# A change to a kernel

A Trainium2 kernel in raw Bass. Each change is traced through the code before it is run; then its result is given, and at the end why.

## The inputs

From the reference program:

~~~python
D_MODEL = 1024
BATCH = 1
SEQ = 256
DEPTH = 2
DEC_BATCH = 8
DEC_SEQ = 8
PAST_LEN = 2048
PAGE_SIZE = 128
MIX_WIDTH = D_MODEL
A_WIDTH = MIX_WIDTH // 2
B_WIDTH = MIX_WIDTH - A_WIDTH
CHUNK_A = 128
A_HEADS = 4
A_HEAD_DIM = A_WIDTH // A_HEADS
B_EXPAND = 128
B_HEADS = B_WIDTH // B_EXPAND
B_DK = B_EXPAND
B_DV = B_WIDTH // B_HEADS
B_QK = B_HEADS * B_DK
CHUNK_B = 64
IN_COLS = 2 * A_WIDTH + 2 * B_QK + 2 * B_WIDTH
SPLITS = [A_WIDTH, 2 * A_WIDTH, 2 * A_WIDTH + B_QK, 2 * A_WIDTH + 2 * B_QK, 2 * A_WIDTH + 2 * B_QK + B_WIDTH]
D_FF = 2816
N_EXPERTS = 8
TOP_K = 2
N_DENSE = (DEPTH + 1) // 2
N_MOE = DEPTH // 2
ALPHA = (2.0 * DEPTH) ** 0.25
BETA = (8.0 * DEPTH) ** -0.25
LN_EPS = 1e-5
RMS_EPS = 1e-6
kernel_name = "hymba_gmlp_hgrn2_deepnorm_adaln_moe_step"
_drawn_inputs = setup_inputs
def setup_inputs(seed: int = 0) -> dict:
    key = jax.random.key(seed)
    ks = jax.random.split(key, 32)
    def nrm(k, shape, scale):
        return jax.random.normal(k, shape, jnp.float32) * scale
    d = D_MODEL
    gate_offset = jnp.concatenate([jnp.zeros((2 * d,), jnp.float32), jnp.ones((d,), jnp.float32),
                                   jnp.zeros((2 * d,), jnp.float32), jnp.ones((d,), jnp.float32)])
    return {
        'x_prompt': nrm(ks[0], (BATCH, SEQ, d), 1.0),
        'x_sample': nrm(ks[1], (DEC_BATCH, DEC_SEQ, d), 1.0),
        'state_hgrn': nrm(ks[2], (DEPTH, DEC_BATCH, B_HEADS, B_DK, B_DV), 0.5),
        'c_prompt': nrm(ks[3], (BATCH, d), 1.0),
        'c_sample': nrm(ks[4], (DEC_BATCH, d), 1.0),
        'w_ada': nrm(ks[5], (DEPTH, d, 6 * d), 0.2 * d ** -0.5),
        'b_ada': nrm(ks[6], (DEPTH, 6 * d), 0.02) + gate_offset,
        'w_in': nrm(ks[7], (DEPTH, d, IN_COLS), d ** -0.5),
        'w_out': nrm(ks[8], (DEPTH, MIX_WIDTH, d), BETA * MIX_WIDTH ** -0.5),
        'a_ln_w': 1.0 + nrm(ks[9], (DEPTH, A_WIDTH), 0.02),
        'a_ln_b': nrm(ks[10], (DEPTH, A_WIDTH), 0.02),
        'a_ws': nrm(ks[11], (DEPTH, A_HEADS, CHUNK_A, CHUNK_A), CHUNK_A ** -0.5),
        'a_bs': 1.0 + nrm(ks[12], (DEPTH, A_HEADS, CHUNK_A), 0.02),
        'lb_logits': nrm(ks[13], (DEPTH, B_QK), 0.5),
        'b_norm_w': 1.0 + nrm(ks[14], (DEPTH, B_DV), 0.02),
        'ln1_w': 1.0 + nrm(ks[15], (DEPTH, d), 0.02),
        'ln1_b': nrm(ks[16], (DEPTH, d), 0.02),
        'ln2_w': 1.0 + nrm(ks[17], (DEPTH, d), 0.02),
        'ln2_b': nrm(ks[18], (DEPTH, d), 0.02),
        'w_ff_gate': nrm(ks[19], (N_DENSE, d, D_FF), d ** -0.5),
        'w_ff_up': nrm(ks[20], (N_DENSE, d, D_FF), d ** -0.5),
        'w_ff_down': nrm(ks[21], (N_DENSE, D_FF, d), BETA * D_FF ** -0.5),
        'w_router': nrm(ks[22], (N_MOE, d, N_EXPERTS), d ** -0.5),
        'e_gate': nrm(ks[23], (N_MOE, N_EXPERTS, d, D_FF), d ** -0.5),
        'e_up': nrm(ks[24], (N_MOE, N_EXPERTS, d, D_FF), d ** -0.5),
        'e_down': nrm(ks[25], (N_MOE, N_EXPERTS, D_FF, d), BETA * D_FF ** -0.5),
    }
def setup_inputs(seed=0):
    import zlib
    import numpy as np
    out = dict(_drawn_inputs(seed))
    spreads = {}
    factors = {'a_ln_w': 8.018, 'a_ln_b': 8.204, 'a_bs': 4.836, 'b_norm_w': 6.038}
    for name, (base, spread) in spreads.items():
        noise = np.random.default_rng([zlib.crc32(name.encode()), seed]).standard_normal(out[name].shape)
        drawn = base * np.exp(spread * noise) if base else spread * noise
        out[name] = __import__('jax').numpy.asarray(drawn.astype(out[name].dtype))
    for name, factor in factors.items():
        out[name] = (out[name] * factor).astype(out[name].dtype)
    return out
~~~

## The kernel

This version passes the check below. Parts that the changes do not touch are left out, as marked.

~~~python
from contextlib import ExitStack
import concourse.bass as bass
from concourse import mybir
ALU = mybir.AluOpType
ACT = mybir.ActivationFunctionType
AX = mybir.AxisListType
F32 = mybir.dt.float32
F32R = mybir.dt.float32r
I32 = mybir.dt.int32
P = 128
class Signal:
    def __init__(self, sem, per=1, base=0):
        self.sem, self.per, self.base = sem, per, base
    def at(self, turn, i=0):
        return turn * self.per + (self.base + i + 1)
def hybrid_trunk(nc, x_prompt, x_sample, state_hgrn, c_prompt, c_sample, w_ada, b_ada, w_in, w_out,
# ... lines 17 to 19 left out
    D = x_prompt.shape[2]
    TP = x_prompt.shape[1]
    NB, DS = x_sample.shape[0], x_sample.shape[1]
    TS = NB * DS
    T = TP + TS
    DEPTH = w_ada.shape[0]
    KD = D // P
    H = a_ws.shape[1]
    AW = H * P
    NE = w_router.shape[2]
# ... lines 30 to 33 left out
    NC = 1 + NB
    TILES = [(0, P), (P, P), (TP, TS)]
    NT = len(TILES)
# ... lines 37 to 42 left out
    WIN_ORDER = [6, 7, 4, 5, 8, 9, 2, 3, 0, 1, 10, 11]
# ... lines 44 to 108 left out
    with ExitStack() as ctx:
        def sb(name, shape, dt=F32, c=ctx):
            return c.enter_context(nc.sbuf_tensor(name, shape, dt))
        def signal(name, per=1, base=0):
            return Signal(ctx.enter_context(nc.semaphore(name)), per, base)
# ... lines 114 to 116 left out
        xT = sb("xT", [P, KD, T])
        ident = sb("ident", [P, P])
        ones = sb("ones", [P, P])
        before = sb("before", [P, P])
# ... lines 121 to 132 left out
        lnA = sb("lnA", [P, DEPTH, 4 * KD])
# ... lines 134 to 137 left out
        w_rt = sb("w_rt", [P, KD, NE])
# ... lines 139 to 154 left out
            S = sb("S", [P, H, T], c=c1)
# ... lines 156 to 175 left out
        with ExitStack() as c2:
            accT = sb("accT", [P, KD, T], c=c2)
            tok_hi = sb("tok_hi", [P, NT, D], F32R, c=c2)
            tok_lo = sb("tok_lo", [P, NT - 1, D], F32R, c=c2)
# ... lines 180 to 182 left out
            G = sb("G", [P, NT, NE, P], F32R, c=c2)
            y_hi = sb("y_hi", [P, D], F32R, c=c2)
            y_lo = sb("y_lo", [P, D], F32R, c=c2)
            sil2 = sb("sil", [P, 2, 512], c=c2)
            aa2 = sb("aa", [P, 2, 512], c=c2)
            sil, aa = (a[:].rearrange("p c n -> p (c n)")[:, 0:2 * T] for a in (sil2, aa2))
            lg = sb("lg", [P, 8, NT, NE], c=c2)
            cmp = sb("cmp", [P, 2, NT, NE, NE], c=c2)
# ... lines 191 to 196 stand in the diff
            with ExitStack() as c4:
                xg1 = [sb("xg1_hi", [P, KD, 2 * P], F32R, c=c4), sb("xg1_lo", [P, KD, 2 * P], F32R, c=c4)]
            dT_hi, dT_lo = ([a[:, 0:2 * T].rearrange("p (j t) -> p j t", t=T) for a in pair]
                            for pair in ((y_hi, tok_hi[:, 0, :]), (y_lo, tok_hi[:, 1, :])))
        with ExitStack() as c3:
            xtok = sb("xtok", [P, NT, D], c=c3)
            crow = sb("crow", [NC, D], c=c3)
            vrow = sb("vrow", [NV, DEPTH, P], c=c3)
            lt = sb("lt", [P, 8, H], c=c3)
        mixer.close()
        with ExitStack() as c5:
# ... lines 208 to 210 left out
            GT = sb("GT", [P, T], F32R, c=c5)
        xg_hi, xg_lo = ([a[i] for a in (xg0, xg1)] for i in range(2))
        bank = [ctx.enter_context(nc.psum_tensor(f"bank{i}", [P, 512], F32)) for i in range(8)]
# ... lines 214 to 233 left out
        hp_ready = signal("hp_ready", 8)
        hs_ready = signal("hs_ready", 8)
# ... lines 236 to 296 left out
        x_ready = signal("x_ready", 2)
# ... lines 298 to 302 left out
        a_lo = signal("a_lo")
        d_mm = signal("d_mm", KD)
# ... lines 305 to 310 stand in the diff
        pos_mm = signal("pos_mm")
        rounds_ready = signal("rounds_ready")
        h2_T = signal("h2_T")
        h2_hi = signal("h2_hi")
        h2_lo = signal("h2_lo")
        G_ready = signal("G_ready", 2)
        posm_moved = signal("posm_moved")
        NF = KD // 2
        gx_mm = signal("gx_mm", NE // 2 * NF)
        xg_hi_ready = signal("xg_hi_ready", NE // 2 * NF)
        xg_lo_ready = signal("xg_lo_ready", NE // 2 * NF)
# ... lines 322 to 329 left out
        GT_mm = signal("GT_mm", NE)
        GT_read = signal("GT_read", NE)
        wsl_ready = signal("wsl_ready", NE)
        sc_mm = signal("sc_mm", NE * KD)
        sc_read = signal("sc_read", NE * KD, base=1)
# ... lines 335 to 418 left out
        def _(pool):
            count = [0]
            def link(ins):
                count[0] += 1
                ins.then_inc(pool_link.sem, 1)
                pool.wait_ge(pool_link.sem, count[0])
# ... lines 425 to 429 left out
            for g in range(4):
                ins = pool.affine_select(out=pick[:], in_=pick[:], compare_op=ALU.not_equal, fill=1.0, base=-32 * g,
# ... lines 432 to 502 left out
            pool.wait_ge(sp_out.sem, 16 * DEPTH)
            pool.wait_ge(cv_out.sem, 32 * DEPTH)
            for h in range(H):
                pool.wait_ge(st_out[h].sem, 16 * DEPTH)
            pool.wait_ge(x_ready.sem, x_ready.at(DEPTH - 1, 0))
            pool.memset(accT[:], 0.0).then_inc(sc_read.sem, 1)
# ... lines 509 to 523 left out
                return u_mm.sem, u_mm.at(c, 1)
            return d_mm.sem, d_mm.at(c, KD - 1)
# ... lines 526 to 533 stand in the diff
            return (bank[1], bank[2]) if i else (bank[7], bank[6])
        @block.tensor
        def _(pe):
# ... lines 537 to 584 left out
            def win_first(l):
                parts_ = [(split_chunk(("win", l, WIN_ORDER[w])), w, m) for w in range(2) for m in range(2)]
                for kk in range(KD):
                    if kk % 2 == 0:
                        pe.wait_ge(h_lo.sem, h_lo.at(l, kk // 2))
                    for (wh, wl), w, m in parts_:
                        cols = slice(m * P, (m + 1) * P)
# ... lines 592 to 598 left out
            def win(l, w):
                wh, wl = split_chunk(("win", l, WIN_ORDER[w]))
                tok = WIN_ORDER[w] // 2 in (1, 4)
                for m in range(NT if tok else 2):
                    pe.wait_ge(proj_read.sem, n_proj[0] - 1)
                    b = proj_bank(n_proj[0])
                    for kk in range(KD):
# ... lines 606 to 609 left out
                        else:
                            cols = slice(m * P, (m + 1) * P)
# ... lines 612 to 669 left out
            for l in range(DEPTH):
# ... lines 671 to 757 left out
                def half_out(j, a):
                    wh, wl = split_chunk(("wout", l, j // 2))
                    cols = slice(j % 2 * P, (j % 2 + 1) * P)
# ... lines 761 to 791 left out
                if l == 0:
                    first = [(split_chunk((kind, 0, 0)), b0 + m, done) for kind, b0, done in (("gate", 1, g_mm), ("up", 3, u_mm))
                             for m in range(2)]
                    for kk in range(KD):
                        if kk % 2 == 0:
                            pe.wait_ge(h_lo.sem, h_lo.at(0, 4 + kk // 2))
                        for n, ((wh, wl), b, done) in enumerate(first):
                            cols = slice(n % 2 * P, (n % 2 + 1) * P)
# ... lines 800 to 829 left out
                                                kk == 0, kk == KD - 1)
                            last.then_inc(done.sem, 1)
# ... lines 832 to 846 stand in the diff
                    for u in range(t):
                        pe.matmul(bank[6][:, t * NE:(t + 1) * NE], ones[:], sel[:, u, :], start=(u == 0), stop=False)
                    for r0, r1, _ in rows_of[t]:
                        pe.matmul(bank[6][r0:r1, t * NE:(t + 1) * NE], before[0:n, 0:r1 - r0], sel[0:n, t, :],
                                  start=(t == 0), stop=True)
                for t, t0, n in VTILES:
# ... lines 853 to 882 stand in the diff
                    for i, (part, t) in enumerate(rows):
                        last = pe.matmul(b[:, 2 * P * j:2 * P * (j + 1)], part[:, t, kk * P:(kk + 1) * P],
                                         G[:, t, 2 * p:2 * p + 2, :].rearrange("p e s -> p (e s)"),
# ... lines 886 to 891 left out
            def gate_up(rd, e, kind, b, part):
# ... lines 893 to 899 left out
                if (kind, b, part) == ("gate", 0, 0) and e % 2 == 0:
                    pe.wait_ge(xg_lo_ready.sem, xg_lo_ready.at(rd, NF * (e // 2) + NF - 1))
# ... lines 902 to 917 left out
            def down(rd, e, b, part):
# ... lines 919 to 923 left out
                for j in range(2):
                    kt = 2 * part + j
                    for half in range(2):
                        cols = slice(512 * half, 512 * half + 512)
                        last = split_mm(bank[5 + half][:, :], aT_hi[:, kt, :], aT_lo[:, kt, :], wh[:, j, cols], wl[:, j, cols],
                                        b == 0 and kt == 0, b == NEB - 1 and kt == EB[b][1] // P - 1, w_moves=True)
                last.then_inc(w_used.sem, 1)
            def token_map(rd, e):
                if e:
# ... lines 933 to 943 stand in the diff
                if m == 0:
                    pe.wait_ge(GT_read.sem, GT_read.at(rd, e))
                    pe.wait_ge(wsl_ready.sem, wsl_ready.at(rd, e))
                    if e % 2 and e < NE - 1:
                        pe.wait_ge(xg_lo_ready.sem, xg_lo_ready.at(rd, NF * (e + 1) // 2 + NF - 1))
                elif e < NE - 1 or m >= 5:
                    pe.wait_ge(sc_read.sem, sc_read.at(rd, KD * e + m - (1 if e < NE - 1 else 5)))
# ... lines 951 to 954 left out
                pe.matmul(b[:, 0:T], y_hi[:, m * P:(m + 1) * P], GT[:], start=True, stop=False)
# ... lines 956 to 961 stand in the diff
                    odd = e % 2 and e < NE - 1
# ... lines 963 to 1028 left out
        def _(act):
            links = [0]
            def link(ins):
                links[0] += 1
                ins.then_inc(act_link.sem, 1)
                act.wait_ge(act_link.sem, links[0])
            done = [0]
            def make_hi(upto):
                while done[0] <= min(upto, NSPLIT - 1):
# ... lines 1038 to 1041 left out
                    act.activation(w_hi[:, i % SPL, :], slot, ACT.Copy).then_inc(hi_ready.sem, 1)
                    done[0] += 1
            def ada_rows(i):
# ... lines 1045 to 1047 left out
                act.activation(nmean[:, 0:CW], bank[ada_bank(i)][:, 0:CW], ACT.Copy).then_inc(ada_row.sem, 1)
            def squares(l, i, m):
                if m == 0:
                    act.wait_ge(sh_mm.sem, sh_mm.at(l, i))
                    act.activation(lnx[:, 2, :], sum_banks(i)[0][:, 0:T], ACT.Copy, scale=1.0 / P).then_inc(sh_ready.sem, 1)
# ... lines 1053 to 1056 left out
                act.activation(lnx[:, m % 2, :], xT[:, m, :], ACT.Square).then_inc(sq_ready.sem, 1)
            def deviation(l, i):
                act.wait_ge(sum_mm.sem, sum_mm.at(l, i))
                a = sum_banks(i)[0][:, 0:T]
                act.activation(lnx[:, 3, :], a, ACT.Copy, scale=1.0 / D).then_inc(md_ready.sem, 1)
# ... lines 1062 to 1067 stand in the diff
                    if (l, i) == (0, 0):
                        act.wait_ge(mod_read.sem, mod_read.at(0, 0))
# ... lines 1070 to 1076 left out
                    for kk in (2 * a, 2 * a + 1):
                        last = act.activation(out[:, kk, 0:TP], xT[:, kk, 0:TP], ACT.Identity, scale=modT[:, sc + kk, 0:1],
                                              bias=modT[:, sh + kk, 0:1])
                    last.then_inc(hp_ready.sem, 1)
                    if (l, i) != (DEPTH - 1, 1):
                        ks = slice(2 * a, 2 * a + 2)
# ... lines 1083 to 1088 stand in the diff
                    act.wait_ge(raw_in[s].sem, rd * (16 * NR // RAW) + 16 * (RAW_USES[s] + i // RAW + 1))
                    if i >= SPL:
                        act.wait_ge(w_used.sem, w_used.at(rd, i - SPL))
                    act.activation(w_hi[:, (NSPLIT + i) % SPL, :], raw[:, s, :], ACT.Copy).then_inc(hi_ready.sem, 1)
# ... lines 1093 to 1102 left out
            for l in range(DEPTH):
                modulated(l, 0, hmix)
                base = split_index[("win", l, WIN_ORDER[0])]
                for w in range(NWIN):
                    make_hi(min(base + w + 2, base + NWIN - 1))
                    what, half = WIN_ORDER[w] // 2, WIN_ORDER[w] % 2
# ... lines 1109 to 1194 left out
                if l == 0:
                    at = {key: split_index[(key[0], 0, key[1])] for key in FFN_ORDER}
                    make_hi(at[("gate", 1)])
                    for c in range(NFC):
# ... lines 1199 to 1207 left out
                        act.activation(dT_hi[c % 2].rearrange("p j t -> p (j t)"), aa[:, :], ACT.Copy).then_inc(a_hi.sem, 1)
                        make_hi(at[("down", c)])
                    make_hi(at[("down", NFC - 1)] + 2)
# ... lines 1211 to 1225 stand in the diff
                act.wait_ge(w_used.sem, w_used.at(rd, i))
            def silu(rd, e, b):
# ... lines 1228 to 1231 left out
            def turned(rd, e, b):
# ... lines 1233 to 1237 left out
                act.activation(aT_hi[:].rearrange("p j s -> p (j s)")[:, 0:w], bank[7][:, 0:w], ACT.Copy).then_inc(ea_hi.sem, 1)
            def weighted(rd, e):
                if e:
                    act.wait_ge(sc_mm.sem, sc_mm.at(rd, KD * e - 1))
                act.wait_ge(wsl_ready.sem, wsl_ready.at(rd, e))
                for half in range(2):
                    act.activation(y_hi[:, 512 * half:512 * half + 512], bank[5 + half][:, :], ACT.Copy,
# ... lines 1245 to 1254 stand in the diff
                    used(rd, e, "gate", 0, 1)
                    silu(rd, e, 0)
# ... lines 1257 to 1265 left out
                    for b in range(1, NEB):
# ... lines 1267 to 1271 left out
                        if b in (3, 4) and odd:
                            gathered(rd, (e + 1) // 2, 3 * (b - 3))
# ... lines 1274 to 1277 left out
                        if b == 3 and odd:
                            gathered(rd, (e + 1) // 2, 1)
                        if parts[b] == 2:
                            used(rd, e, "up", b, 1)
                        if b == 2:
# ... lines 1283 to 1290 stand in the diff
                                gathered(rd, (e + 1) // 2, 2)
                            used(rd, e, "down", b - 1, 1)
# ... lines 1293 to 1297 left out
            act.wait_ge(rounds_ready.sem, 1)
            rounds = act.value_load(rounds_i[0:1, 0:1], min_val=1, max_val=NT)
# ... lines 1300 to 1304 left out
            for a in range(4):
                act.wait_ge(xn_ready.sem, xn_ready.at(DEPTH - 1, 4 + a))
                for kk in (2 * a, 2 * a + 1):
                    last = act.activation(xT[:, kk, :], xT[:, kk, :], ACT.Identity, scale=vecT[:, DEPTH - 1, V_LN2W + kk:V_LN2W + kk + 1],
                                          bias=vecT[:, DEPTH - 1, V_LN2B + kk:V_LN2B + kk + 1])
                last.then_inc(y_ready.sem, 1)
            for t, t0, n in VTILES:
                act.wait_ge(out_T.sem, NT + t + 1)
                act.activation(xtok[0:n, t, D // 2:D], bank[(6, 7, 0)[t]][0:n, :], ACT.Copy).then_inc(out_read[1].sem, 1)
        @block.vector
        def _(dve):
            links = [0]
            def link(ins):
                links[0] += 1
                ins.then_inc(dve_link.sem, 1)
                dve.wait_ge(dve_link.sem, links[0])
# ... lines 1321 to 1328 left out
            def expert_lo(rd, first, upto):
                for i in range(first, min(upto, NR - 1) + 1):
                    s, r = moe_raw(i), (NSPLIT + i) % SPL
                    dve.wait_ge(hi_ready.sem, rd * NR + (NSPLIT + i + 1))
                    dve.tensor_tensor(w_lo[:, r, :], raw[:, s, :], w_hi[:, r, :].bitcast(F32),
                                      ALU.subtract).then_inc(lo_ready.sem, 1)
# ... lines 1335 to 1345 left out
            def minus_mean(l, i, a):
                ks = slice(2 * a, 2 * a + 2)
# ... lines 1348 to 1357 left out
            def normalise(l, i, a):
                ks = slice(2 * a, 2 * a + 2)
                if a:
                    minus_mean(l, i, a)
                dve.tensor_tensor(xT[:, ks, :], xT[:, ks, :], quarter(nmean[:], a), ALU.mult).then_inc(xn_ready.sem, 1)
                dve.wait_ge(xn_ready.sem, xn_ready.at(l, 4 * i + a))
            def modulate(l, i, out):
                sh, sc = 3 * KD * i, 3 * KD * i + KD
                def low(a):
                    ks = slice(2 * a, 2 * a + 2)
                    dve.wait_ge(h_hi.sem, h_hi.at(l, 4 * i + a))
                    dve.tensor_tensor(act_lo[:, ks, :], out[:, ks, :], act_hi[:, ks, :].bitcast(F32),
                                      ALU.subtract).then_inc(h_lo.sem, 1)
# ... lines 1371 to 1374 left out
                for a in range(4):
                    ks = slice(2 * a, 2 * a + 2)
                    if (l, i) != (0, 0):
                        normalise(l if i else l - 1, 1 - i, a)
                    link(dve.tensor_tensor(samples(out[:, ks, TP:T]), samples(xT[:, ks, TP:T]), per_seq(sc + 2 * a, 2), ALU.mult))
                    dve.tensor_tensor(samples(out[:, ks, TP:T]), samples(out[:, ks, TP:T]), per_seq(sh + 2 * a, 2),
                                      ALU.add).then_inc(hs_ready.sem, 1)
                    if a and (l, i) != (DEPTH - 1, 1):
# ... lines 1383 to 1388 stand in the diff
                src, w0 = (l, 0) if i else (l - 1, 2 * KD)
                for kk in range(KD):
                    last = dve.tensor_scalar(xT[:, kk, :], xT[:, kk, :], lnA[:, src, w0 + kk:w0 + kk + 1],
                                             lnA[:, src, w0 + KD + kk:w0 + KD + kk + 1], ALU.mult, ALU.add)
                last.then_inc(x_ready.sem, 1)
                dve.wait_ge(x_ready.sem, x_ready.at(src, 1 - i))
            def modulation(l, part):
                a, b = (0, 2 * KD) if part == 0 else (2 * KD, NM)
                dve.wait_ge(ada_T.sem, DEPTH * NADA if l else b * P // CW)
                bias = vecT[:, l, V_ADA + a:V_ADA + b].unsqueeze(2).to_broadcast([P, b - a, NC])
                link(dve.tensor_tensor(modT[:, a:b, :], bank[0][:, a * NC:b * NC].rearrange("p (m c) -> p m c", c=NC), bias, ALU.add))
                sc = 4 * KD if part else KD
                ins = dve.tensor_scalar(modT[:, sc:sc + KD, :], modT[:, sc:sc + KD, :], 1.0, None, ALU.add)
                if (l, part) != (0, 0):
# ... lines 1403 to 1405 left out
                    scale, shift = modT[:, sc:sc + KD, :], modT[:, sc - KD:sc, :]
                    link(dve.tensor_tensor(fold[:], scale, b, ALU.mult))
                    link(dve.tensor_tensor(shift, shift, fold[:], ALU.add))
                    ins = dve.tensor_tensor(scale, scale, w, ALU.mult)
                ins.then_inc(mod_read.sem, 1)
                dve.wait_ge(mod_read.sem, mod_read.at(l, part))
            def gated(m, b, gt, ready, read):
                dve.scalar_tensor_tensor(xT[:, m, 0:TP], b[:, 0:TP], modT[:, gt + m, 0:1], xT[:, m, 0:TP], ALU.mult, ALU.add)
                tmp = nmean[:, m % 2 * TS:(m % 2 + 1) * TS]
                dve.tensor_tensor(tmp.rearrange("p (b s) -> p b s", s=DS), b[:, TP:T].rearrange("p (b s) -> p b s", s=DS),
                                  modT[:, gt + m, 1:NC].unsqueeze(2).to_broadcast([P, NB, DS]), ALU.mult).then_inc(*read)
                dve.wait_ge(*ready)
                return dve.tensor_tensor(xT[:, m, TP:T], xT[:, m, TP:T], tmp, ALU.add)
            def add_channels(l):
                for a in range(2):
                    ks = slice(4 * a, 4 * a + 4)
# ... lines 1422 to 1454 left out
            for l in range(DEPTH):
# ... lines 1456 to 1648 left out
                if l == 0:
                    at = {key: split_index[(key[0], 0, key[1])] for key in FFN_ORDER}
                    def gather_down(c):
                        for m in range(KD):
                            i = KD * c + m
                            dve.wait_ge(d_mm.sem, i + 1)
                            if c < NFC - 2:
                                if c:
                                    dve.wait_ge(d_added.sem, d_added.at(c - 1, m))
                                    ins = dve.tensor_tensor(accT[:, m, :], accT[:, m, :], bank[5 + i % 3][:, 0:T], ALU.add)
                                else:
                                    ins = dve.tensor_copy(accT[:, m, :], bank[5 + i % 3][:, 0:T])
# ... lines 1661 to 1677 left out
                    def product(c):
                        for m in range(2):
# ... lines 1680 to 1683 left out
                            dve.tensor_tensor(aa[:, m * T:(m + 1) * T], sil[:, m * T:(m + 1) * T], bank[3 + m][:, 0:T],
                                              ALU.mult).then_inc(a_ready.sem, 1)
                    def low_part(c):
                        dve.wait_ge(a_hi.sem, a_hi.at(c))
                        dve.tensor_tensor(dT_lo[c % 2].rearrange("p j t -> p (j t)"), aa[:, :],
                                          dT_hi[c % 2].rearrange("p j t -> p (j t)").bitcast(F32), ALU.subtract).then_inc(a_lo.sem, 1)
# ... lines 1690 to 1705 left out
                    gather_down(NFC - 1)
                    center(l, 1, KD - 2)
# ... lines 1708 to 1717 stand in the diff
            for t in range(NT):
                mine = lg[:, 0, t, :].unsqueeze(2).to_broadcast([P, NE, NE])
                other = lg[:, 0, t, :].unsqueeze(1).to_broadcast([P, NE, NE])
                dve.tensor_tensor(cmp[:, 0, t], other, mine, ALU.is_gt)
                last = dve.tensor_tensor(cmp[:, 1, t], other, mine, ALU.is_equal)
            link(last)
            link(dve.tensor_tensor(cmp[:, 1], cmp[:, 1], lower_e[:].unsqueeze(1).to_broadcast([P, NT, NE, NE]), ALU.mult))
# ... lines 1725 to 1769 stand in the diff
                i = MOE_AT[e, kind, b, part]
                expert_lo(rd, i + SPL, i + SPL)
            def gated(rd, e, b):
# ... lines 1773 to 1777 left out
                dve.tensor_tensor(aa2[:, b % 2, 0:w], sil2[:, b % 2, 0:w], bank[3 + b % 2][:, 0:w], ALU.mult).then_inc(ea_ready.sem, 1)
            def turned(rd, e, b):
                w = EB[b][1]
                dve.wait_ge(ea_hi.sem, ea_hi.at(rd, NEB * e + b))
                dve.tensor_tensor(aT_lo[:].rearrange("p j s -> p (j s)")[:, 0:w], bank[7][:, 0:w],
                                  aT_hi[:].rearrange("p j s -> p (j s)")[:, 0:w].bitcast(F32), ALU.subtract).then_inc(ea_lo.sem, 1)
            def weighted(rd, e):
                for half in range(2):
                    cols = slice(512 * half, 512 * half + 512)
                    dve.wait_ge(yw_hi.sem, yw_hi.at(rd, 2 * e + half))
                    dve.scalar_tensor_tensor(y_lo[:, cols], bank[5 + half][:, :], wslot[:, e:e + 1], y_hi[:, cols].bitcast(F32),
                                             ALU.mult, ALU.subtract).then_inc(yw_lo.sem, 1)
            def scattered(rd, e, m):
                dve.wait_ge(sc_mm.sem, sc_mm.at(rd, KD * e + m))
                if e:
                    dve.wait_ge(sc_read.sem, sc_read.at(rd, KD * (e - 1) + m))
# ... lines 1794 to 1804 stand in the diff
                    used(rd, e, "gate", 0, 1)
                    if e:
                        used(rd, e - 1, "down", NEB - 2, 0)
# ... lines 1808 to 1814 stand in the diff
                    if e:
                        used(rd, e - 1, "down", NEB - 1, 0)
                        weighted(rd, e - 1)
                    for b in range(1, NEB):
# ... lines 1819 to 1834 left out
                            gated(rd, e, b)
                        used(rd, e, "up", b, 0)
# ... lines 1837 to 1848 stand in the diff
                            used(rd, e, "down", b - 1, 0)
                            if b == 3 and odd:
                                gathered(rd, (e + 1) // 2, 2)
# ... lines 1852 to 1861 left out
                dve.wait_ge(sc_read.sem, sc_read.at(rd, NE * KD - 1))
            dve.wait_ge(rounds_ready.sem, 1)
# ... lines 1864 to 1871 stand in the diff
                normalise(DEPTH - 1, 1, a)
            for t, t0, n in VTILES:
# ... lines 1874 to 1897 left out
~~~

## The check

Each version is built for the chip and then run in the instruction-level simulator with its race detector on. The run must end, and the outputs must be finite and agree with the reference within bounds. A version can fail by a data race, a semaphore race, a deadlock, NaN or inf, wrong values, a read of memory that it has not written, or a refusal by the build. The simulator fills memory that was never written with NaN and refuses most reads of bytes that still belong to an earlier tile. The race detector takes semaphore waits and drains, with what follows from them, as order. Queue order serves between TensorE's matmuls and transposes, except in the row-tile case below; on another engine it does not order a compute instruction's write after an earlier compute instruction's read, whatever the distance. It also counts as data races, when nothing orders them, two engines on one PSUM bank and 32-partition quadrant, reads included; two matmuls from different row tiles of one tiling mode into one bank and quadrant; and two Pool instructions in which different Q7 cores both read or both write the same 16 partitions, the cores being counted from each operand's start partition. A wait on an engine's compute instruction covers its earlier compute instructions. Most reads of SBUF or PSUM bytes last written under another tensor's name are refused, padding included.

## Change 1, to the kernel above

~~~diff
--- before.py
+++ after.py
@@ -191,6 +191,8 @@
             red = sb("red", [P, 8, NT], c=c2)
             wslot = sb("wslot", [P, NE], c=c2)
             cnt = sb("cnt", [P, 16], c=c2)
+            spread = sb("spread", [P, NT, P + 2 * NE], F32R, c=c2)
+            lgT = sb("lgT", [NE, T], c=c2)
             rounds_i = sb("rounds_i", [P, 1], I32, c=c2)
             with ExitStack() as c4:
                 hf = sb("hf", [P, KD, T], c=c4)
@@ -305,6 +307,9 @@
         d_read = signal("d_read", KD)
         d_added = signal("d_added", KD)
         rt_mm = signal("rt_mm")
+        rt_row = signal("rt_row")
+        rt_T = signal("rt_T")
+        spread_ready = signal("spread_ready", 2)
         rt_sub = signal("rt_sub")
         rt_exp = signal("rt_exp")
         sel_ready = signal("sel_ready")
@@ -526,8 +531,12 @@
         TWO_BANKS = group_ada[6, 0][0]
         def ada_bank(i):
             return (6, 5 if ADA_A <= i < TWO_BANKS else 7)[i % 2]
+        def gather_bank(p, f):
+            return (0, 7, 3, 4)[f] if p == 0 else 0
         sel, comb, posm = lg[:, 3], lg[:, 5], lg[:, 6]
         TOP_K = 2
+        H2 = [(half, t) for half in range(2) for t in range(NT)]
+        MW = P + 2 * NE
         NROWS = 7 * DEPTH + 1
         VTILES = [(0, 0, P), (1, P, P), (2, TP, TS)]
         def sum_banks(i):
@@ -832,15 +841,30 @@
                     for m in range(KD - 4, KD):
                         sums(l, 1, m)
             rows_of = [[(0, P, 0)], [(0, P, P)], [(0, TS, TP), (TS, P, TP)]]
+            def turn_tokens(i):
+                half, t = H2[i]
+                if i >= 4:
+                    pe.wait_ge(h2_lo.sem, i - 3)
+                for kk in range(4):
+                    for r0, r1, t0 in rows_of[t]:
+                        last = pe.matmul(bank[1 + i % 4][r0:r1, kk * P:(kk + 1) * P], hf[:, 4 * half + kk, t0:t0 + r1 - r0],
+                                         ident[:], start=True, stop=True)
+                last.then_inc(h2_T.sem, 1)
             for a in range(4):
                 pe.wait_ge(hp_ready.sem, hp_ready.at(DEPTH - 1, 4 + a))
                 pe.wait_ge(hs_ready.sem, hs_ready.at(DEPTH - 1, 4 + a))
                 for kk in (2 * a, 2 * a + 1):
-                    for t in range(NT):
-                        for r0, r1, t0 in rows_of[t]:
-                            last = pe.matmul(bank[5 + t][r0:r1, 0:NE], hf[:, kk, t0:t0 + r1 - r0], w_rt[:, kk, :],
-                                             start=(kk == 0), stop=(kk == KD - 1))
-            last.then_inc(rt_mm.sem, 1)
+                    last = pe.matmul(bank[5][0:NE, 0:T], w_rt[:, kk, :], hf[:, kk, :], start=(kk == 0), stop=(kk == KD - 1))
+                if a == 3:
+                    last.then_inc(rt_mm.sem, 1)
+                if a:
+                    turn_tokens(a - 1)
+            pe.wait_ge(rt_row.sem, 1)
+            for t in range(NT):
+                for r0, r1, t0 in rows_of[t]:
+                    last = pe.matmul(bank[5][r0:r1, 384 + t * NE:384 + (t + 1) * NE], lgT[:, t0:t0 + r1 - r0], ident[0:NE, 0:NE],
+                                     start=True, stop=True)
+            last.then_inc(rt_T.sem, 1)
             def places():
                 pe.wait_ge(sel_ready.sem, 1)
                 for t, t0, n in VTILES:
@@ -853,30 +877,20 @@
                     last = pe.matmul(bank[6][:, NT * NE:(NT + 1) * NE], ones[0:n, :], sel[0:n, t, :],
                                      start=(t == 0), stop=(t == NT - 1))
                 last.then_inc(pos_mm.sem, 1)
-            i = 0
-            for t in range(NT):
-                for half in range(2):
-                    if i >= 4:
-                        pe.wait_ge(h2_lo.sem, i - 3)
-                    for kk in range(4):
-                        for r0, r1, t0 in rows_of[t]:
-                            last = pe.matmul(bank[1 + i % 4][r0:r1, kk * P:(kk + 1) * P], hf[:, 4 * half + kk, t0:t0 + r1 - r0],
-                                             ident[:], start=True, stop=True)
-                    last.then_inc(h2_T.sem, 1)
-                    i += 1
-                    if i == 3:
-                        places()
-            pe.wait_ge(h2_lo.sem, 2 * NT)
+            turn_tokens(3)
+            turn_tokens(4)
+            places()
+            turn_tokens(5)
             def fill(rd, p, f):
                 if p == 0:
-                    if f >= 2:
-                        pe.wait_ge(xg_lo_ready.sem, xg_lo_ready.at(rd, f - 2))
+                    if f % 2 == 0:
+                        pe.wait_ge(h2_lo.sem, NT * (f // 2 + 1))
                 elif f == 0:
                     pe.wait_ge(GT_read.sem, GT_read.at(rd, 2 * p - 1))
                     pe.wait_ge(wsl_ready.sem, wsl_ready.at(rd, 2 * p - 1))
                 else:
                     pe.wait_ge(xg_lo_ready.sem, xg_lo_ready.at(rd, NF * p + f - 1))
-                b = bank[7 if p == 0 and f % 2 else 0]
+                b = bank[gather_bank(p, f)]
                 for j in range(2):
                     kk = 2 * f + j
                     rows = [(tok_hi, 0), (tok_hi, 1), (tok_lo, 0), (tok_lo, 1), (tok_hi, 2)]
@@ -933,11 +947,11 @@
                     pe.wait_ge(sc_read.sem, sc_read.at(rd, KD * e - 1))
                 if e == 1:
                     pe.wait_ge(G_ready.sem, G_ready.at(rd, 1))
+                if e == 0:
+                    pe.wait_ge(spread_ready.sem, 2)
                 for t, t0, n in VTILES:
-                    pe.transpose(bank[0][:, t0:t0 + n], G[0:n, t, e, :].bitcast(F32), ident[0:n, 0:n])
-                for t, t0, n in VTILES:
-                    last = pe.matmul(bank[0][:, T:T + 1], G[0:n, t, e, :].bitcast(F32), comb[0:n, t, e:e + 1],
-                                     start=(t == 0), stop=(t == NT - 1))
+                    last = pe.matmul(bank[0][:, MW * t + P - n:MW * (t + 1)], G[0:n, t, e, :], spread[0:n, t, P - n:MW],
+                                     start=True, stop=True)
                 last.then_inc(GT_mm.sem, 1)
             def scatter(rd, e, m):
                 b = bank[m % 5 if e == NE - 1 else 0]
@@ -956,6 +970,7 @@
                 pe.matmul(b[:, 0:T], y_lo[:, m * P:(m + 1) * P], GT[:], start=False, stop=True).then_inc(sc_mm.sem, 1)
             def experts(rd):
                 pe.wait_ge(G_ready.sem, G_ready.at(rd, 0))
+                pe.wait_ge(sc_read.sem, rd * (NE * KD) + 1)
                 for f in range(NF):
                     fill(rd, 0, f)
                 for e in range(NE):
@@ -1062,6 +1077,10 @@
                 act.activation(lnx[:, 2, :], a, ACT.Square, scale=1.0 / D).then_inc(msq_ready.sem, 1)
                 act.wait_ge(var_ready.sem, var_ready.at(l, i))
                 act.activation(nmean[:], nmean[:], ACT.Sqrt, bias=eps[:, 0:1]).then_inc(sd_ready.sem, 1)
+            def tokens_high(i):
+                half, t = H2[i]
+                act.wait_ge(h2_T.sem, i + 1)
+                act.activation(tok_hi[:, t, 512 * half:512 * half + 512], bank[1 + i % 4][:, :], ACT.Copy).then_inc(h2_hi.sem, 1)
             def modulated(l, i, out):
                 sh, sc = 3 * KD * i, 3 * KD * i + KD
                 for a in range(4):
@@ -1083,6 +1102,8 @@
                         act.wait_ge(hp_ready.sem, hp_ready.at(l, 4 * i + a))
                         act.wait_ge(hs_ready.sem, hs_ready.at(l, 4 * i + a))
                         act.activation(act_hi[:, ks, :], out[:, ks, :], ACT.Copy).then_inc(h_hi.sem, 1)
+                    elif a >= 2:
+                        tokens_high(a - 2)
             def expert_hi(rd, first, upto):
                 for i in range(first, min(upto, NR - 1) + 1):
                     s = moe_raw(i)
@@ -1211,15 +1232,26 @@
                     for m in range(KD):
                         squares(l, 1, m)
                     deviation(l, 1)
+            act.wait_ge(rt_mm.sem, 1)
+            act.activation(lgT[:], bank[5][0:NE, 0:T], ACT.Copy).then_inc(rt_row.sem, 1)
+            tokens_high(2)
+            act.activation(spread[:, 0:2, 0:P], ident[:].unsqueeze(1).to_broadcast([P, 2, P]), ACT.Copy)
+            act.activation(spread[0:TS, 2, P - TS:P], ident[0:TS, 0:TS], ACT.Copy).then_inc(spread_ready.sem, 1)
+            tokens_high(3)
             act.wait_ge(rt_sub.sem, 1)
             act.activation(lg[:, 1], lg[:, 1], ACT.Exp).then_inc(rt_exp.sem, 1)
-            for i, (t, half) in enumerate((t, half) for t in range(NT) for half in range(2)):
-                act.wait_ge(h2_T.sem, i + 1)
-                act.activation(tok_hi[:, t, 512 * half:512 * half + 512], bank[1 + i % 4][:, :], ACT.Copy).then_inc(h2_hi.sem, 1)
+            tokens_high(4)
+            act.wait_ge(hs_ready.sem, hs_ready.at(DEPTH - 1, 7))
+            act.wait_ge(hp_ready.sem, hp_ready.at(DEPTH - 1, 7))
+            for kk in range(KD):
+                last = act.activation(xT[:, kk, :], xT[:, kk, :], ACT.Identity, scale=lnA[:, DEPTH - 1, kk:kk + 1],
+                                      bias=lnA[:, DEPTH - 1, KD + kk:KD + kk + 1])
+            last.then_inc(x_ready.sem, 1)
+            tokens_high(5)
             def gathered(rd, p, f):
                 act.wait_ge(gx_mm.sem, gx_mm.at(rd, NF * p + f))
                 act.activation(xg_hi[p % 2][:, 2 * f:2 * f + 2, :].rearrange("p k s -> p (k s)"),
-                               bank[7 if p == 0 and f % 2 else 0][:, :], ACT.Copy).then_inc(xg_hi_ready.sem, 1)
+                               bank[gather_bank(p, f)][:, :], ACT.Copy).then_inc(xg_hi_ready.sem, 1)
             def used(rd, e, kind, b, part):
                 i = MOE_AT[e, kind, b, part]
                 expert_hi(rd, i + SPL, i + SPL)
@@ -1245,10 +1277,12 @@
                                    scale=wslot[:, e:e + 1]).then_inc(yw_hi.sem, 1)
             def experts(rd):
                 act.wait_ge(sc_read.sem, rd * (NE * KD) + 1)
-                for f in range(NF):
+                expert_hi(rd, 0, 0)
+                gathered(rd, 0, 0)
+                expert_hi(rd, 1, 1)
+                for f in range(1, NF):
                     gathered(rd, 0, f)
-                    if f:
-                        expert_hi(rd, f - 1, f - 1)
+                expert_hi(rd, 2, 2)
                 for e in range(NE):
                     odd = e % 2 and e < NE - 1
                     used(rd, e, "gate", 0, 0)
@@ -1283,8 +1317,9 @@
                             act.wait_ge(GT_mm.sem, GT_mm.at(rd, e))
                             if e:
                                 act.wait_ge(sc_mm.sem, sc_mm.at(rd, KD * e - 1))
-                            act.activation(wslot[:, e:e + 1], bank[0][:, T:T + 1], ACT.Copy).then_inc(wsl_ready.sem, 1)
-                            act.activation(GT[:], bank[0][:, 0:T], ACT.Copy).then_inc(GT_read.sem, 1)
+                            act.activation(GT[:, 0:TP].rearrange("p (t n) -> p t n", n=P),
+                                           bank[0][:, 0:2 * MW].rearrange("p (t n) -> p t n", n=MW)[:, :, 0:P], ACT.Copy)
+                            act.activation(GT[:, TP:T], bank[0][:, 2 * MW + P - TS:2 * MW + P], ACT.Copy).then_inc(GT_read.sem, 1)
                         if b < NEB - 1:
                             used(rd, e, "down", b - 1, 0)
                             if b == 3 and odd:
@@ -1383,6 +1418,8 @@
                         low(a - 1)
                 if (l, i) != (DEPTH - 1, 1):
                     low(3)
+                if (l, i) == (DEPTH - 1, 1):
+                    return
                 dve.wait_ge(hp_ready.sem, hp_ready.at(l, 4 * i + 3))
                 if (l, i) == (0, 0):
                     return
@@ -1708,10 +1745,17 @@
                     center(l, 1, KD - 1)
                     make_lo(at[("down", NFC - 1)] + 2)
                     deviation(l, 1)
-            dve.wait_ge(rt_mm.sem, 1)
-            for t in range(NT):
-                last = dve.tensor_copy(lg[:, 0, t, :], bank[5 + t][:, 0:NE])
-            link(last)
+            def tokens_low(i):
+                half, t = H2[i]
+                cols = slice(512 * half, 512 * half + 512)
+                r0 = TS if t == 2 else 0
+                dve.wait_ge(h2_hi.sem, i + 1)
+                dve.tensor_tensor((tok_hi if t == 2 else tok_lo)[r0:P, t, cols], bank[1 + i % 4][r0:P, :],
+                                  tok_hi[r0:P, t, cols].bitcast(F32), ALU.subtract).then_inc(h2_lo.sem, 1)
+            tokens_low(0)
+            tokens_low(1)
+            dve.wait_ge(rt_T.sem, 1)
+            link(dve.tensor_copy(lg[:, 0], bank[5][:, 384:384 + NT * NE].rearrange("p (t e) -> p t e", e=NE)))
             over_e = lambda r: red[:, r, :].unsqueeze(2).to_broadcast([P, NT, NE])
             link(dve.tensor_reduce(red[:, 0, :], lg[:, 0], AX.X, ALU.max))
             dve.tensor_tensor(lg[:, 1], lg[:, 0], over_e(0), ALU.subtract).then_inc(rt_sub.sem, 1)
@@ -1725,45 +1769,41 @@
             link(dve.tensor_tensor(cmp[:, 0], cmp[:, 0], cmp[:, 1], ALU.add))
             link(dve.tensor_reduce(lg[:, 2], cmp[:, 0], AX.X, ALU.add))
             dve.tensor_scalar(sel, lg[:, 2], TOP_K - 0.5, None, ALU.is_lt).then_inc(sel_ready.sem, 1)
-            for i, (t, half) in enumerate((t, half) for t in range(NT) for half in range(2)):
-                cols = slice(512 * half, 512 * half + 512)
-                dve.wait_ge(h2_hi.sem, i + 1)
-                if t < 2:
-                    ins = dve.tensor_tensor(tok_lo[:, t, cols], bank[1 + i % 4][:, :], tok_hi[:, t, cols].bitcast(F32),
-                                            ALU.subtract)
-                else:
-                    ins = dve.tensor_tensor(tok_hi[TS:P, t, cols], bank[1 + i % 4][TS:P, :], tok_hi[TS:P, t, cols].bitcast(F32),
-                                            ALU.subtract)
-                ins.then_inc(h2_lo.sem, 1)
-                if i == 1:
-                    dve.wait_ge(rt_exp.sem, 1)
-                    dve.wait_ge(sel_ready.sem, 1)
-                    link(dve.tensor_reduce(red[:, 1, :], lg[:, 1], AX.X, ALU.add))
-                    link(dve.reciprocal(red[:, 2, :], red[:, 1, :]))
-                    link(dve.tensor_tensor(lg[:, 1], lg[:, 1], over_e(2), ALU.mult))
-                    link(dve.tensor_tensor(lg[:, 4], lg[:, 1], sel, ALU.mult))
-                    link(dve.tensor_reduce(red[:, 3, :], lg[:, 4], AX.X, ALU.add))
-                    link(dve.reciprocal(red[:, 4, :], red[:, 3, :]))
-                    link(dve.tensor_tensor(comb, lg[:, 4], over_e(4), ALU.mult))
-                if i == 3:
-                    dve.wait_ge(pos_mm.sem, 1)
-                    link(dve.tensor_reduce(cnt[:, 8:9], bank[6][:, NT * NE:(NT + 1) * NE], AX.X, ALU.max))
-                    dve.tensor_scalar(cnt[:, 9:10], cnt[:, 8:9], P + 0.5, 1.0, ALU.is_gt, ALU.add)
-                    link(dve.tensor_scalar(cnt[:, 10:11], cnt[:, 8:9], 2 * P + 0.5, None, ALU.is_gt))
-                    dve.tensor_tensor(rounds_i[:], cnt[:, 9:10], cnt[:, 10:11], ALU.add).then_inc(rounds_ready.sem, 1)
-                    link(dve.scalar_tensor_tensor(posm, bank[6][:, 0:NT * NE].rearrange("p (t e) -> p t e", e=NE), 1.0, sel,
-                                                  ALU.add, ALU.mult))
-                    link(dve.tensor_scalar(posm, posm, -1.0, None, ALU.add))
-            def mark_slots(rd, p):
+            tokens_low(2)
+            dve.wait_ge(rt_exp.sem, 1)
+            dve.wait_ge(sel_ready.sem, 1)
+            link(dve.tensor_reduce(red[:, 1, :], lg[:, 1], AX.X, ALU.add))
+            link(dve.reciprocal(red[:, 2, :], red[:, 1, :]))
+            link(dve.tensor_tensor(lg[:, 1], lg[:, 1], over_e(2), ALU.mult))
+            link(dve.tensor_tensor(lg[:, 4], lg[:, 1], sel, ALU.mult))
+            link(dve.tensor_reduce(red[:, 3, :], lg[:, 4], AX.X, ALU.add))
+            link(dve.reciprocal(red[:, 4, :], red[:, 3, :]))
+            link(dve.tensor_tensor(comb, lg[:, 4], over_e(4), ALU.mult))
+            dve.wait_ge(pos_mm.sem, 1)
+            link(dve.tensor_reduce(cnt[:, 8:9], bank[6][:, NT * NE:(NT + 1) * NE], AX.X, ALU.max))
+            dve.tensor_scalar(cnt[:, 9:10], cnt[:, 8:9], P + 0.5, 1.0, ALU.is_gt, ALU.add)
+            link(dve.tensor_scalar(cnt[:, 10:11], cnt[:, 8:9], 2 * P + 0.5, None, ALU.is_gt))
+            dve.tensor_tensor(rounds_i[:], cnt[:, 9:10], cnt[:, 10:11], ALU.add).then_inc(rounds_ready.sem, 1)
+            link(dve.scalar_tensor_tensor(posm, bank[6][:, 0:NT * NE].rearrange("p (t e) -> p t e", e=NE), 1.0, sel,
+                                          ALU.add, ALU.mult))
+            link(dve.tensor_scalar(posm, posm, -1.0, None, ALU.add))
+            def mark_slots(p):
                 for e in range(2 * p, 2 * p + 2):
                     for t in range(NT):
                         last = dve.tensor_scalar(G[:, t, e, :], col_iota[:], posm[:, t, e:e + 1], None, ALU.is_equal)
                 if p in (0, NE // 2 - 1):
                     last.then_inc(G_ready.sem, 1)
+            mark_slots(0)
+            tokens_low(3)
+            tokens_low(4)
+            tokens_low(5)
+            link(dve.tensor_copy(spread[:, :, P:P + NE], comb))
+            dve.tensor_tensor(spread[:, :, P + NE:MW], comb, spread[:, :, P:P + NE].bitcast(F32),
+                              ALU.subtract).then_inc(spread_ready.sem, 1)
             def gathered(rd, p, f):
                 dve.wait_ge(xg_hi_ready.sem, xg_hi_ready.at(rd, NF * p + f))
                 ks = slice(2 * f, 2 * f + 2)
-                dve.tensor_tensor(xg_lo[p % 2][:, ks, :].rearrange("p k s -> p (k s)"), bank[7 if p == 0 and f % 2 else 0][:, :],
+                dve.tensor_tensor(xg_lo[p % 2][:, ks, :].rearrange("p k s -> p (k s)"), bank[gather_bank(p, f)][:, :],
                                   xg_hi[p % 2][:, ks, :].rearrange("p k s -> p (k s)").bitcast(F32),
                                   ALU.subtract).then_inc(xg_lo_ready.sem, 1)
             def used(rd, e, kind, b, part):
@@ -1794,11 +1834,10 @@
                 dve.tensor_tensor(accT[:, m, :], accT[:, m, :], bank[m % 5 if e == NE - 1 else 0][:, 0:T], ALU.add).then_inc(sc_read.sem, 1)
             def experts(rd):
                 dve.wait_ge(sc_read.sem, rd * (NE * KD) + 1)
-                mark_slots(rd, 0)
+                expert_lo(rd, 0, 0)
                 for f in range(NF):
                     gathered(rd, 0, f)
-                    if f:
-                        expert_lo(rd, f - 1, f - 1)
+                expert_lo(rd, 1, 2)
                 for e in range(NE):
                     odd = e % 2 and e < NE - 1
                     used(rd, e, "gate", 0, 0)
@@ -1808,7 +1847,7 @@
                         used(rd, e - 1, "down", NEB - 2, 1)
                         turned(rd, e - 1, NEB - 1)
                     else:
-                        mark_slots(rd, 1)
+                        mark_slots(1)
                     used(rd, e, "up", 0, 0)
                     gated(rd, e, 0)
                     used(rd, e, "up", 0, 1)
@@ -1837,12 +1876,21 @@
                         if b == 3 and odd:
                             gathered(rd, (e + 1) // 2, 1)
                         if e == 0 and b in (1, 2):
-                            mark_slots(rd, b + 1)
+                            mark_slots(b + 1)
+                        if e == 4 and b == 1:
+                            dve.tensor_scalar(posm, posm, -float(P), None, ALU.add).then_inc(posm_moved.sem, 1)
+                            dve.wait_ge(posm_moved.sem, rd + 1)
+                            mark_slots(0)
                         if parts[b] == 2:
                             gated(rd, e, b)
                             if b == 1 and e:
                                 scattered(rd, e - 1, 2)
                             used(rd, e, "up", b, 1)
+                        if b == 2:
+                            dve.wait_ge(GT_mm.sem, GT_mm.at(rd, e))
+                            dve.tensor_reduce(wslot[:, e:e + 1], bank[0][:, 0:NT * MW].rearrange("p (t n) -> p t n", n=MW)[:, :, P:MW]
+                                              .rearrange("p t (g e) -> p t g e", e=NE)[:, :, :, e], AX.XY,
+                                              ALU.add).then_inc(wsl_ready.sem, 1)
                         if b < NEB - 1:
                             if b == 1 and e:
                                 scattered(rd, e - 1, 3)
@@ -1864,8 +1912,6 @@
             rounds = dve.value_load(rounds_i[0:1, 0:1], min_val=1, max_val=NT)
             with dve.Fori(0, rounds) as rd:
                 experts(rd)
-                dve.tensor_scalar(posm, posm, -float(P), None, ALU.add).then_inc(posm_moved.sem, 1)
-                dve.wait_ge(posm_moved.sem, rd + 1)
             add_channels(DEPTH - 1)
             deviation(DEPTH - 1, 1)
             for a in range(4):
~~~

### Trace

1. Hunks in order.
- New SBUF `spread` [P,3,144] F32R and `lgT` [8,320], scope c2.
- New signals `rt_row`, `rt_T`, `spread_ready`.
- `gather_bank` gives (0,7,3,4) for p=0; `H2` is half-major; `MW`=144.
- PE router: logits into bank5[0:8,0:320], turned into bank5 columns 384:408; `turn_tokens` into banks 1..4.
- PE order: turn 3, turn 4, `places`, turn 5; `wait_ge(h2_lo, 2*NT)` removed; new waits in `fill`.
- `token_map`: one matmul per tile of `G` against `spread` into bank0.
- PE `experts` waits `sc_read`.
- ACT `tokens_high`, `lgT` copy, identity part of `spread`, `xT` affine with `x_ready`.
- ACT `gathered` banks, `expert_hi` order, `GT` copies; `wslot` write removed.
- DVE `modulate` returns early; `tokens_low`; `mark_slots(0)` hoisted; `comb` into `spread`; `posm` shift moved to e==4; `wslot` by a reduce of bank0.

2. Bank5. ACT reads [0:8,0:320] after `rt_mm`; PE waits `rt_row` before writing 384:408; DVE waits `rt_T`. The three uses form a chain. Shapes: N=320 ≤ 512; the turn has K=8, with `lgT` and `ident[0:8,0:8]` both at partition 0, one row tile. For t=2 the outputs are partitions 0:64 and 64:128, both from columns 256:320, which duplicates the samples as `rows_of` intends. Each is `start=True, stop=True`, so cleared bits harm nothing.

3. Token turns. i=0..5 map to banks 1,2,3,4,1,2 and (half,t) = (0,0),(0,1),(0,2),(1,0),(1,1),(1,2). Turn 0 runs at a=1 and needs hf kk 0..3, covered by waits a=0,1. Turns 1, 2 are half 0. Turn 3 follows the a=3 waits. Turn 4 waits `h2_lo`≥1, turn 5 ≥2; `tokens_low(0)`, `(1)` wait `h2_hi`, so ACT's read of the bank is also done. For t=2, DVE overwrites `tok_hi[64:128,2]` after `h2_hi`≥i+1.

4. Can the interleave deadlock? ACT at a=2 of `modulated(1,1)` runs `tokens_high(0)`, needing turn 0, needing `hp`/`hs` a≤1, already issued. `tokens_high(1)` comes after `hp_ready` a=3 is issued; turn 1 needs a=2. DVE: low 0, low 1, `rt_T` (PE needs only `rt_row`, ACT needs `rt_mm`). `rt_sub`, `sel_ready`, low 2 (ACT `tokens_high(2)` needs turn 2, issued). ACT `tokens_high(3)` needs turn 3, just after `rt_T`. Exp follows, giving `rt_exp`. `places` needs `sel_ready` and turn 4's `h2_lo`≥1. Lows 3..5 follow highs 3..5, whose turns need only `h2_lo`≥2. The chain runs through.

5. Aliases. `dT_hi[1]`/`dT_lo[1]` live in `tok_hi[:,0]`, `[:,1]`, written by ACT/DVE and read by PE in layer 0. ACT's `tok_hi` write waits `h2_T`, a later PE matmul in layer 1, which covers those reads. `tok_hi` and `hf` are live together in c2/c4, at distinct addresses. `xg0` is declared in omitted lines; if it shares `hf`'s bytes, ACT `gathered` waits `gx_mm`, a matmul after turn 5, covering every PE read of `hf`.

6. `fill` at p=0. f=0, bank0, kk 0,1: `h2_lo`≥3 covers half 0 of all tiles. f=1, bank7, same wait. f=2, bank3: `h2_lo`≥6 covers low 2, its last reader, and half 1. f=3, bank4: low 3, covered. In round 1, `sc_read`≥65 covers the last scatters reading banks 0..4, and round 0's bank7 reads precede them on DVE, which waited `ea_hi`. The first gate matmul waits `xg_lo_ready.at(rd,3)`, so banks 3, 4 are read before the up matmuls reuse them. Bank6's DVE reads precede `mark_slots(0)` and thus `G_ready`.

7. `spread` contents. ACT writes [:,0:2,0:128] and [0:64,2,64:128]; DVE writes [:,:,128:144]. PE reads t=0,1 columns 0:144 and t=2 partitions 0:64, columns 64:144: all written. `wait_ge(spread_ready, 2)` needs both single increments, so only the full count meets it; ACT's increment covers its earlier copy. `spread` may lie over mixer bytes; ACT's write comes after `rt_mm`, itself after `hs_ready` a=3, late in the layer. Output columns: t=0 0:144, t=1 144:288, t=2 352:432, below 512. ACT reads 0:128, 144:272, 352:416. DVE reads 128:144, 272:288, 416:432. Summing hi and lo over tiles at index e gives the slot weight.

8. `posm` and `G`. Round 0 uses the hoisted `mark_slots(0)`, increment 1 = `G_ready.at(0,0)`; p=3 gives 2; the e==4 call gives 3 = `at(1,0)`. The shift comes after all of the round's marks at e=0. Does rewriting G[e=0,1] at e=4 race PE reads? DVE has waited `GT_mm.at(rd,3)` at e=3, a matmul later than `token_map(1)` and the p=0 fills. The `posm_moved` wait after the `posm` add orders its read. Values hold.

9. `x_ready`. DVE skips the (1,0) increment, ACT supplies it: count `at(1,0)`=3 unchanged. ACT's write of `xT` waits `hs_ready`/`hp_ready` at index 7, covering both engines' reads. The Pool memset of `accT` follows it, then `sc_read`=1, which DVE `experts` waits on, ordering the later DVE use of `xT`.

10. Bank0 after `token_map`. Before the change both reads were on ACT. Now:
ACT, b==2: `act.wait_ge(GT_mm.sem, GT_mm.at(rd, e))`, then two activations reading `bank[0]`, all 128 partitions, the second incrementing `GT_read`.
DVE, b==2: `dve.wait_ge(GT_mm.sem, GT_mm.at(rd, e))`, then `tensor_reduce` reading `bank[0]`, all 128 partitions, incrementing `wsl_ready`.
At rd=0, e=0 both wait `GT_mm`≥1 and read different columns of one bank and the same four quadrants. The Trainium skill, "PSUM — Partial Sum Buffer", states that a ScalarE read against a VectorE read in one bank and quadrant collides even on disjoint columns, and the check counts it.

11. Does anything order the two reads? DVE has no wait on `GT_read`. Its waits just before are `used(rd,e,"up",2,·)`, on `hi_ready` from ACT's `used(rd,e,"up",b,·)`, which ACT issues before its `if b == 2` block. `gated(rd,e,2)` has omitted waits; ACT's printed `GT` block sits at the end of its b==2 trip, after its up handling. In the other direction ACT waits `wsl_ready.at(rd,e)` only in `weighted(rd,e)`, which reads the finished down result and so comes later; the `GT` block waits only `GT_mm` and `sc_mm.at(rd, KD*e-1)`, both PE increments. At e=0 no `sc_mm` wait exists. `GT_mm` precedes both reads and orders neither against the other. ACT lines 1267 to 1271 and 1274 to 1277 and DVE lines 1819 to 1834 are left out; the printed lines leave the pair unordered for every expert.

12. Remaining: the `wslot` overwrite is of column e only, last read a round earlier and covered by `sc_read`. PE's next bank0 write (`scatter` m=0, `fill` f=0) waits both `GT_read` and `wsl_ready`. F32R matmul legality at N=144 and N=80, K=64: the Trainium skill does not say. SBUF growth is 1728+1280 = 3008 bytes per partition; the total cannot be formed.

13. Weighing. Counts, values and the router chain close. The missing order in steps 10 and 11 is present on every schedule, first at round 0, expert 0, block 2. A build refusal for space or the float32r operands would come earlier but has no printed support. The forecast is a PSUM bank conflict on bank0 between ACT's `GT` copies and DVE's `wslot` reduce.

Verdict before the run: it fails with a data race (chance of passing: 10 in 100).

### Result

The version failed with a data race.

~~~text
PsumBankConflict: PSUM bank conflict (core 0): DVE READ(bank0) and the earlier Activation READ(bank0) both use PSUM bank 0, partitions 0-31, and nothing orders them: the earlier instruction is Activation instruction #447 and engine DVE is only synchronized with Activation instructions through #445.
Prior Instruction I-12935 : ACT Activation out=[dt.float32r@GT_set+256:[[320, 128], [1, 64]]] in=[dt.float32@bank0_set+352:[[512, 128], [1, 64]], 0, 1, 0] func=ActivationFunctionType.Copy  update:S[GT_read]++1
Current Instruction I-16658 : DVE TensorReduce wait:S[GT_mm]>=R[DVE_tmp_16655] out=[dt.float32@wslot_set:[[8, 128], [1, 1]]] in=[dt.float32@bank0_set+128:[[512, 128], [144, 3], [8, 2]]] op=AluOpType.add axis=AxisListType.XY  update:S[wsl_ready]++1
Prior Instruction Traceback:
  File
~~~

## Trying a fix

Steps 10 and 11 found this: I-12935 is the second `GT` copy, Activation #447; I-16658 is DVE's `wslot` reduce, ordered only through #445. The reduce must wait `GT_read.at(rd, e)`, which already implies `GT_mm`. The printed traceback is cut.

~~~diff
--- before.py
+++ after.py
@@ -1888,5 +1888,5 @@
                             used(rd, e, "up", b, 1)
                         if b == 2:
-                            dve.wait_ge(GT_mm.sem, GT_mm.at(rd, e))
+                            dve.wait_ge(GT_read.sem, GT_read.at(rd, e))
                             dve.tensor_reduce(wslot[:, e:e + 1], bank[0][:, 0:NT * MW].rearrange("p (t n) -> p t n", n=MW)[:, :, P:MW]
                                               .rearrange("p t (g e) -> p t g e", e=NE)[:, :, :, e], AX.XY,
~~~

`GT_read` rises after the second copy, so both ACT reads precede the reduce. ACT's `GT` block waits only on PE, and `token_map` already needed the previous expert's last `sc_read`, so no new cycle is visible. PE still waits both `GT_read` and `wsl_ready` before rewriting bank0. Counts and space are unchanged. The remaining risk is a later fault in experts or rounds that the run had not reached. Chance of passing: 83 in 100.

The patched version passed the check.

The pass confirms the cause. The patch cures the fault: the copies into `GT` now finish before the `wslot` reduce starts, and the change is otherwise kept whole. It gives up only the overlap of the two reads, which share a bank and may not run together. That the reduce "must" wait for `GT_read` is too strong: any order between the two reads would do, and the patch makes one. That no new cycle arises rested in part on left-out ACT lines before the `GT` block; the run ended, so none arose there. The printed code shows no second place to mend. The hunk was tested alone; the patched version was not run on a chip.

## Why change 1 failed

The rule comes from the check, which counts two engines on one PSUM bank and quadrant as a data race, reads included, and from the Trainium skill, "PSUM — Partial Sum Buffer". In the passing kernel ACT made both reads of the `token_map` result, so no second engine was there to collide.

On a chip, reads that overlap in time would raise `PSUM_COLLISION`, status 1004, and can return wrong `GT` or `wslot` values.

The trace in hindsight. Steps 10 and 11 decided it, with the right pair, bank and expert 0. One phrase in step 11 is false: the `GT` block "sits at the end of its b==2 trip"; `used(rd, e, "down", b - 1, 0)` follows it. The finding stands, since the block still comes after the up handling. Step 7 gives DVE's read of bank0 too wide: the message's `[144, 3], [8, 2]` names two columns in each of its three ranges, not all sixteen. The conflict does not depend on the columns. Step 11 rested on left-out ACT and DVE lines; the run showed that they held no covering wait. Step 5 (`xg0`) also leaned on left-out lines. The build accepted the added 3008 bytes and the float32r operands, which steps 12 and 13 had left open. The patched version passing shows no second fault in the simulator.

To carry over. When a read of a PSUM bank moves from one engine to another while a second read of the same bank and 32-partition quadrant stays behind, check that semaphore waits or drains, directly or through a chain, order one read after the other has completed. A shared wait on the producing matmul does not separate them, even on disjoint columns.
